# A change to a kernel

A Trainium2 kernel in raw Bass. Each change is traced through the code before it is run; then its result is given, and at the end why.

## The inputs

From the reference program:

~~~python
D_MODEL = 1024
BATCH = 1
SEQ = 1024
DEPTH = 2
PLE_DIM = 256
N_HEADS_DIFF = 4
DIFF_HEAD_DIM = 128
DIFF_HALF = DIFF_HEAD_DIM // 2
N_HEADS_FOX = 4
FOX_HEAD_DIM = 128
DIFF_W = N_HEADS_DIFF * DIFF_HEAD_DIM
FOX_W = N_HEADS_FOX * FOX_HEAD_DIM
MIX_W_EVEN = DIFF_W + FOX_W
EVEN_IN = 3 * DIFF_W + 3 * FOX_W + N_HEADS_FOX
Q_BLOCK = 128
GLA_HEADS = 4
GLA_DK = (D_MODEL // 2) // GLA_HEADS
GLA_DV = D_MODEL // GLA_HEADS
GLA_LOWRANK = 16
GLA_GATE_NORM = 16.0
GLA_CHUNK = 64
MIX_W_ODD = GLA_HEADS * GLA_DV
ODD_IN = 2 * GLA_HEADS * GLA_DK + 2 * GLA_HEADS * GLA_DV + GLA_LOWRANK
D_FF = 4 * D_MODEL
EPS = 1e-6
N_EVEN = (DEPTH + 1) // 2
N_ODD = DEPTH // 2
kernel_name = "hybrid_diff_fox_gla_trunk"
_drawn_inputs = setup_inputs
def setup_inputs(seed: int = 0) -> dict:
    key = jax.random.key(seed)
    ks = jax.random.split(key, 32)
    def nrm(k, shape, scale):
        return jax.random.normal(k, shape, jnp.float32) * scale
    def gain(k, shape):
        return 1.0 + 0.02 * jax.random.normal(k, shape, jnp.float32)
    return {
        "x": nrm(ks[0], (BATCH, SEQ, D_MODEL), 1.0),
        "p": nrm(ks[1], (DEPTH, BATCH, SEQ, PLE_DIM), 1.0),
        "norm_mix": gain(ks[2], (DEPTH, D_MODEL)),
        "norm_mlp": gain(ks[3], (DEPTH, D_MODEL)),
        "norm_ple": gain(ks[4], (DEPTH, D_MODEL)),
        "norm_final": gain(ks[5], (D_MODEL,)),
        "even_w_in": nrm(ks[6], (N_EVEN, D_MODEL, EVEN_IN), D_MODEL ** -0.5),
        "even_b_f": jax.random.uniform(ks[7], (N_EVEN, N_HEADS_FOX), jnp.float32, 1.0, 4.0),
        "lam_q1": nrm(ks[8], (N_EVEN, DIFF_HALF), 0.1),
        "lam_k1": nrm(ks[9], (N_EVEN, DIFF_HALF), 0.1),
        "lam_q2": nrm(ks[10], (N_EVEN, DIFF_HALF), 0.1),
        "lam_k2": nrm(ks[11], (N_EVEN, DIFF_HALF), 0.1),
        "diff_subln": gain(ks[12], (N_EVEN, DIFF_HEAD_DIM)),
        "even_w_o": nrm(ks[13], (N_EVEN, MIX_W_EVEN, D_MODEL), MIX_W_EVEN ** -0.5),
        "odd_w_in": nrm(ks[14], (N_ODD, D_MODEL, ODD_IN), D_MODEL ** -0.5),
        "odd_w_gk": nrm(ks[15], (N_ODD, GLA_LOWRANK, GLA_HEADS * GLA_DK), GLA_LOWRANK ** -0.5),
        "odd_b_gk": nrm(ks[16], (N_ODD, GLA_HEADS * GLA_DK), 0.1),
        "gla_onorm": gain(ks[17], (N_ODD, GLA_DV)),
        "odd_w_o": nrm(ks[18], (N_ODD, MIX_W_ODD, D_MODEL), MIX_W_ODD ** -0.5),
        "w_up": nrm(ks[19], (DEPTH, D_MODEL, D_FF), D_MODEL ** -0.5),
        "w_down": nrm(ks[20], (DEPTH, D_FF, D_MODEL), D_FF ** -0.5),
        "w_ple_gate": nrm(ks[21], (DEPTH, D_MODEL, D_MODEL), D_MODEL ** -0.5),
        "w_ple_proj": nrm(ks[22], (DEPTH, PLE_DIM, D_MODEL), PLE_DIM ** -0.5),
    }
def setup_inputs(seed=0):
    import zlib
    import numpy as np
    out = dict(_drawn_inputs(seed))
    spreads = {}
    factors = {'norm_ple': 49.634,
     'norm_final': 7.282,
     'lam_k1': 8.0,
     'lam_q2': 8.0,
     'diff_subln': 5.114,
     'odd_b_gk': 3.101,
     'gla_onorm': 30.901,
     'norm_mlp': 2.786}
    for name, (base, spread) in spreads.items():
        noise = np.random.default_rng([zlib.crc32(name.encode()), seed]).standard_normal(out[name].shape)
        drawn = base * np.exp(spread * noise) if base else spread * noise
        out[name] = __import__('jax').numpy.asarray(drawn.astype(out[name].dtype))
    for name, factor in factors.items():
        out[name] = (out[name] * factor).astype(out[name].dtype)
    return out
~~~

## The kernel

This version passes the check below. Parts that the changes do not touch are left out, as marked.

~~~python
from contextlib import ExitStack
import concourse.bass as bass
from concourse import mybir
from concourse.alu_op_type import AluOpType as ALU
F32 = mybir.dt.float32
F32R = mybir.dt.float32r
I32 = mybir.dt.int32
ACT = mybir.ActivationFunctionType
AX = mybir.AxisListType.X
ds = bass.ds
P = 128
D = 1024
SEQ = 1024
KT = D // P
# ... lines 15 to 21 stand in the diff
DK = 128
DV = 256
LOWRANK = 16
# ... lines 25 to 30 left out
LOW_ROW = 32
GATE_ROWS = LOW_ROW + DIFF_HEADS
# ... lines 33 to 39 stand in the diff
GROUPS = [1 if i < 4 else 2 for i in range(NQT)]
GROUPS_HEAD = sum(GROUPS)
class Share:
    def __init__(self, counts, units):
        left = KT * units - sum(counts)
        assert left >= 0, left
# ... lines 46 to 59 left out
class Idx:
# ... lines 61 to 66 left out
    def times(self, m):
        return Idx(self.c * m, [(k * m, r) for k, r in self.terms])
# ... lines 69 to 74 left out
    def at(self, add=0):
        v = self.c + add
        for k, r in self.terms:
            v = r * k + v
        return v
    def cols(self, n, scale=None, add=0):
        s = self.times(n if scale is None else scale)
        return ds(s.at(add), n)
class Chain:
    def __init__(self, eng, sem):
        self.eng, self.sem, self.base, self.n = eng, sem, Idx(0), 0
# ... lines 86 to 92 left out
    def leave(self, iterations, steps):
        assert self.n == steps, (self.n, steps)
        base, n = self.saved
# ... lines 96 to 116 stand in the diff
    with ctx:
        def overlay(*groups):
# ... lines 119 to 128 left out
        def sem(name):
            return ctx.enter_context(nc.semaphore(name))
# ... lines 131 to 138 stand in the diff
             ("pt_hi", [P, NQT, 256], F32R), ("pt_lo", [P, NQT, 256], F32R),
             ("v_t", [P, SEQ], F32), ("c_row", [P, SEQ], F32),
             ("q_raw", [P, SEQ], F32), ("k_raw", [P, SEQ], F32)],
            [("o_below", [P, 7, SEQ], F32), ("lmask_built", [P, 8, P], F32)],
            [("o_raw1", [P, KT, SEQ], F32),
             ("dec", [P, SEQ], F32), ("lev", [P, SEQ], F32), ("att", [P, SEQ], F32),
# ... lines 145 to 147 left out
        b_hi, b_lo, o_raw, pt_hi, pt_lo = m["b_hi"], m["b_lo"], m["o_raw"], m["pt_hi"], m["pt_lo"]
# ... lines 149 to 162 left out
        wraw = sb("wraw", [P, 2, KT, P])
        whi = sb("whi", [P, 2, KT, P], F32R)
        wlo = sb("wlo", [P, 2, KT, P], F32R)
        rstd = sb("rstd", [P, SEQ])
        m = overlay([("sumsq", [P, 2, HALF], F32)],
                    [("q2_rest", [P, SEQ], F32R)])
        sumsq, q2_rest = m["sumsq"], m["q2_rest"]
        m = overlay([("zt", [P, 2, HALF], F32), ("zs", [P, 2, HALF], F32)],
                    [("cm", [P, SEQ], F32R), ("q1_rest", [P, SEQ], F32R)])
        zt, zs, cm, q1_rest = m["zt"], m["zs"], m["cm"], m["q1_rest"]
        ones = sb("ones", [P, P])
# ... lines 174 to 179 stand in the diff
        gcol = sb("gcol", [P, 7 * KT])
        colc = sb("colc", [P, 64])
# ... lines 182 to 193 left out
        EPSC = 60
        MARK = 50
# ... lines 196 to 201 stand in the diff
        x_hi_ready, x_lo_ready = sem("x_hi_ready"), sem("x_lo_ready")
        sq_ready, sq_added = sem("sq_ready"), sem("sq_added")
# ... lines 204 to 221 left out
        h_loaded = [sem("h_loaded0"), sem("h_loaded1")]
        h_spilled, p_loaded, out_stored = sem("h_spilled"), sem("p_loaded"), sem("out_stored")
# ... lines 224 to 229 stand in the diff
                                                         sem("lev_sum"), sem("lev_done"))
        ktok_in, ktok_sum, ktok_ready = sem("ktok_in"), sem("ktok_sum"), sem("ktok_ready")
# ... lines 232 to 242 left out
        def state_c(c):
# ... lines 244 to 249 stand in the diff
        def _(sp):
            def load_panel(p):
                if not (isinstance(p.at(), int) and p.at() < 2):
                    sp.wait_ge(w_lo_ready, p.at(-1))
                sp.dma_start(wraw[:, p.parity].rearrange("p k m -> p (k m)"),
                             panels[p.cols(1)].rearrange("a p n -> p (a n)")).then_inc(w_loaded[p.parity], 16)
            def load_panels(first, count):
                if count % 2:
                    load_panel(Idx(first))
                    first, count = first + 1, count - 1
                with sp.Fori(0, count // 2) as i:
                    for s in range(2):
                        load_panel(Idx(first + s, [(2, i)]))
            for layer, st in enumerate(PLAN):
# ... lines 264 to 283 left out
                def residual(o, first):
                    src = x_t if layer == 0 else h_dram
                    for s in range(2):
                        if not (first and layer == 0):
                            sp.wait_ge(h_loaded[s], (o.half() + 4 * layer).times(16).at())
                        sp.dma_start(h[:, (o + s).cols(1)].rearrange("p a n -> p (a n)"),
                                     src[(o + s).cols(1)].rearrange("a p n -> p (a n)")).then_inc(h_loaded[s], 16)
# ... lines 291 to 297 stand in the diff
                        sp.wait_ge(final_ready, (KT - FINAL_GP) * half + o + 2)
                    else:
                        sp.wait_ge(final_gp, FINAL_GP * half + o - (KT - FINAL_GP) + 2)
                    sp.dma_start(out_t[o:o + 2, :, half_cols(half)].rearrange("a p n -> p a n"),
                                 h[:, o:o + 2, half_cols(half)]).then_inc(out_stored, 16)
            sp.wait_ge(out_stored, 16 * KT)
        @block.tensor
        def _(pe):
            def product(out, hi_w, lo_w, hi_x, lo_x, start, stop):
                nc.tensor.matmul(out, hi_w, hi_x, start=start, stop=False, skip_group_check=True)
                nc.tensor.matmul(out, hi_w, lo_x, start=False, stop=False, skip_group_check=True)
                return nc.tensor.matmul(out, lo_w, hi_x, start=False, stop=stop, skip_group_check=True)
# ... lines 310 to 314 left out
            def unit(p, half, hi, lo, x_base=None, k_order=range(KT), places=range(KT), half_major=False):
# ... lines 316 to 321 left out
                for n in places:
# ... lines 323 to 325 left out
                    last = product(gemm_ps[:, half], whi[:, s, k], wlo[:, s, k],
# ... lines 327 to 329 left out
            def panel(p, hi, lo, x_base=None, norm=None, k_order=range(KT), begun=0, half_major=False):
                for half in range(2):
                    unit(p, half, hi, lo, x_base, k_order, range(begun, KT), half_major)
                    if norm is not None and half == 0:
                        norm_sums(norm)
# ... lines 335 to 342 left out
            def stage(p, count, hi, lo, x_base=None, norm=None, k_order=range(KT), begun=0, half_major=False):
                if x_base is not None:
                    for s in range(2):
                        first = s == 0
                        panel(p + s, hi, lo, x_base if first else None, norm if first else None,
                              k_order if first else range(KT), begun if first else 0, half_major)
                    p, count = p + 2, count - 2
                with pe.Fori(0, count // 2) as i:
                    for s in range(2):
                        panel(p + Idx(s, [(2, i)]), hi, lo)
# ... lines 353 to 443 left out
            def gla_head(hd, share, first, v_panel, following):
# ... lines 445 to 478 left out
                for c in range(NQT):
# ... lines 480 to 487 left out
                    for t in range(2):
                        out = s_ps[:, c % 2, t * P:(t + 1) * P]
                        last = nc.tensor.matmul(out, v_tok[:, c, t * P:(t + 1) * P], att[:, cs], start=True,
                                                stop=(c == 0))
                        if c >= 1:
                            last = nc.tensor.matmul(out, state_c(c - 1)[:, t * P:(t + 1) * P], q_dec[:, cs],
# ... lines 494 to 500 left out
                for half in range(2):
                    last = nc.tensor.matmul(s_ps[:, 0, half_cols(half)], ones[:], dec[:, half_cols(half)],
                                            start=True, stop=True)
                last.then_inc(on_sum, 1)
                fill(20)
            def rest_of_layer(layer):
# ... lines 507 to 522 stand in the diff
                    s = p % 2
                    pe.wait_ge(w_lo_ready, p + 1)
                    if j == 0:
                        pe.wait_ge(p_lo_ready, layer + 1)
# ... lines 527 to 529 left out
                    for e in range(2):
# ... lines 531 to 534 left out
                        for b in range(2):
                            for k in range(2):
                                o = k * HALF + (2 * e + b) * P
                                last = product(s_ps[:, 1 - e, half_cols(b)], wh[:, o:o + P], wl[:, o:o + P],
# ... lines 539 to 589 left out
        def _(gp):
# ... lines 591 to 648 left out
            for layer, st in enumerate(PLAN):
                if layer == 1:
                    gp.wait_ge(h_spilled, 16 * KT)
                    gp.wait_ge(x_lo_ready, st["x_mix"] + 16)
                    gp.wait_ge(masks_stored, 16)
                    gp.dma_start(lmask[:].rearrange("p a n -> p (a n)"), m_dram).then_inc(masks_loaded, 16)
                    with gp.Fori(0, GLA_HEADS) as hd:
# ... lines 656 to 661 stand in the diff
                def spill(o):
                    gp.wait_ge(h_ready, o.times(2).at(2))
                    gp.dma_start(h_dram[o.cols(1)].rearrange("a p n -> p (a n)"),
                                 h[:, o.cols(1)].rearrange("p a n -> p (a n)")).then_inc(h_spilled, 16)
                all_squares(st["norm"] + 3, spill if layer == 0 else None)
            for half in range(2):
                gp.wait_ge(norm_root, 2 * 6 + half + 1)
# ... lines 669 to 674 left out
        def _(act):
            steps = Chain(act, a_step)
            A = nc.scalar.activation
            eps = colc[:, EPSC:EPSC + 1]
            def w_hi(p):
                if p.at() is not None and isinstance(p.at(), int) and p.at() >= PANELS:
                    return
                act.wait_ge(w_loaded[p.parity], p.half().times(16).at(16))
                if not (isinstance(p.at(), int) and p.at() < 2):
                    act.wait_ge(unit_ready, p.times(2).at(-2))
                A(whi[:, p.parity], wraw[:, p.parity], ACT.Copy).then_inc(w_hi_ready, 1)
            def finish(n, o, half, next_hi):
                a = o.times(2) + (16 * n + half)
                src = h[:, o.cols(1), half_cols(half)].rearrange("p a n -> p (a n)")
                if not (isinstance(a.at(), int) and a.at() < 2):
                    act.wait_ge(sq_added, a.at(-1))
                A(zs[:, half], src, ACT.Square).then_inc(sq_ready, 1)
                if next_hi is not None:
                    A(next_hi[:, o.cols(1), half_cols(half)].rearrange("p a n -> p (a n)"), src, ACT.Copy,
                      scale=gcol[:, o.cols(1, add=KT * n)]).then_inc(x_hi_ready, 1)
# ... lines 695 to 805 left out
            def gla_head(hd, share, first, following):
# ... lines 807 to 831 left out
                for t, dst in enumerate((dec, lev)):
                    last = A(dst[:], o_raw1[:, (hd.times(2) + t).cols(1)].rearrange("p a n -> p (a n)"), ACT.Square)
# ... lines 834 to 842 left out
            def pairs(count, body):
                with act.Fori(0, count // 2) as i:
                    for s in range(2):
                        body(Idx(s, [(2, i)]))
            def rest_of_layer(layer):
                st = PLAN[layer]
                def wo(o):
                    for half in range(2):
                        act.wait_ge(unit_free, (o + st["wo"]).times(2).at(half + 1))
                        finish(st["norm"] + 1, o, half, b_hi)
# ... lines 853 to 878 stand in the diff
                def sigmoid(p, o, half):
                    act.wait_ge(unit_free, p.times(2).at(half + 1))
                    act.wait_ge(sq_added, (o.times(2) + (16 * (st["norm"] + 3) + half)).at(-1))
                    A(zs[:, half], zt[:, half], ACT.Sigmoid).then_inc(sig_ready, 1)
                def finish_gated(o, half):
                    act.wait_ge(h_ready, o.times(2).at(16 * layer + half + 1))
# ... lines 885 to 964 left out
        def _(dve):
            steps = Chain(dve, v_step)
            V = nc.vector
            def w_lo(p):
                if isinstance(p.at(), int) and p.at() >= PANELS:
                    return
                dve.wait_ge(w_hi_ready, p.at(1))
                V.tensor_tensor(wlo[:, p.parity], wraw[:, p.parity], whi[:, p.parity],
                                ALU.subtract).then_inc(w_lo_ready, 1)
            def tile_of(t, o, half):
                return t[:, o.cols(1), half_cols(half)].rearrange("p a n -> p (a n)")
            def split_lo(n, o, half, x, hi, lo):
                dve.wait_ge(x_hi_ready, x.at(1))
                V.scalar_tensor_tensor(tile_of(lo, o, half), tile_of(h, o, half), gcol[:, o.cols(1, add=KT * n)],
                                       tile_of(hi, o, half), ALU.mult, ALU.subtract).then_inc(x_lo_ready, 1)
            def norm_scale(n):
                dve.wait_ge(norm_root, 2 * n + 2)
            def bank(half, rows=P):
                return gemm_ps[0:rows, half]
# ... lines 984 to 1166 left out
            def gla_head(hd, share, first, following):
# ... lines 1168 to 1248 left out
                for t in range(2):
                    o = o_raw1[:, (hd.times(2) + t).cols(1)].rearrange("p a n -> p (a n)")
                    last = V.tensor_tensor(o, o, dec[:], ALU.mult)
                steps.link(last)
                take(len(share.counts))
            def pairs(count, body, links=0):
                with dve.Fori(0, count // 2) as i:
                    steps.enter(i, links)
                    for s in range(2):
                        body(Idx(s, [(2, i)]))
                    steps.leave(count // 2, links)
            def rest_of_layer(layer):
                st = PLAN[layer]
                def wo(o):
                    for half in range(2):
                        u = (o + st["wo"]).times(2) + half
                        if half == 0:
                            dve.wait_ge(h_loaded[o.parity], (o.half() + 4 * layer).times(16).at(16))
                        dve.wait_ge(unit_ready, u.at(1))
                        V.tensor_tensor(tile_of(h, o, half), bank(half), tile_of(h, o, half),
                                        ALU.add).then_inc(unit_free, 1)
                        split_lo(st["norm"] + 1, o, half, o.times(2) + (st["x_mlp"] + half), b_hi, b_lo)
# ... lines 1271 to 1301 stand in the diff
                norm_scale(n - 1)
                def gate_in(p, half):
                    dve.wait_ge(unit_ready, p.times(2).at(half + 1))
                    V.tensor_tensor(zt[:, half], bank(half), rstd[:, half_cols(half)], ALU.mult).then_inc(unit_free, 1)
# ... lines 1306 to 1435 left out
def kernel(**inputs):
# ... lines 1437 to 1439 left out
    a = {k: np.asarray(v) for k, v in inputs.items()}
    def panel(w):
        k, n = w.shape
        return w.reshape(k // P, P, n // P, P).transpose(2, 1, 0, 3).reshape(n // P, P, -1)
    def padded(w):
# ... lines 1445 to 1455 stand in the diff
    even, odd = a["even_w_in"][0], a["odd_w_in"][0]
    W = DIFF_HEADS * P
    cols = lambda w, c: panel(w[:, c:c + P])
    stream = [panel(padded(twice(even[:, 6 * W:])))]
# ... lines 1460 to 1467 left out
    def gate(hd):
        g = 4 * W + hd * DV
        return [cols(odd, g), cols(odd, g + P)]
    stream += vqk(0) + vqk(1) + gate(0) + vqk(2) + gate(1) + vqk(3) + gate(2) + gate(3)
    stream += layer_tail(a["odd_w_o"][0], 1)
    gains = [g for i in range(2) for g in (a["norm_mix"][i], a["norm_mlp"][i], a["norm_ple"][i])]
    arrays = {
# ... lines 1475 to 1480 stand in the diff
        "g_sub": a["diff_subln"].reshape(P, 1),
        "w_gk": a["odd_w_gk"][0],
        "b_gk": a["odd_b_gk"].reshape(GLA_HEADS, DK).T,
        "g_on": a["gla_onorm"].reshape(2, P).T,
# ... lines 1485 to 1490 left out
    args.append(nc.dram_tensor("out_t", [KT, P, SEQ], F32, kind="ExternalOutput").ap())
# ... lines 1492 to 1495 left out
~~~

## The check

Each version is built for the chip and then run in the instruction-level simulator with its race detector on. The run must end, and the outputs must be finite and agree with the reference within bounds. A version can fail by a data race, a semaphore race, a deadlock, NaN or inf, wrong values, a read of memory that it has not written, or a refusal by the build. The simulator fills memory that was never written with NaN and refuses most reads of bytes that still belong to an earlier tile.

## Change 1, to the kernel above

~~~diff
--- before.py
+++ after.py
@@ -15,7 +15,11 @@
 HALF = SEQ // 2
 NQT = SEQ // P
 FF = 4 * D
-CHUNKS = FF // D
+CHUNKS = FF // HALF
+UPS = HALF // P
+FOLDED = CHUNKS - 1
+PAIRS = KT // 2
+BLOCKS = 7
 HEADS = 8
 DIFF_HEADS = 4
 GLA_HEADS = 4
@@ -33,7 +37,7 @@
 SUB_LAG = DIFF_HEADS
 O_ORDER = [0, 1, 2, 4, 5, 6, 3, 7]
 PANELS_MIX = 1 + 3 * HEADS
-PANELS_MLP = 2 * KT * CHUNKS
+PANELS_MLP = UPS * CHUNKS + PAIRS
 PANELS_LAYER = PANELS_MIX + KT + PANELS_MLP + 4 + KT
 PANELS = 2 * PANELS_LAYER
 FINAL_GP = 2
@@ -96,21 +100,34 @@
         self.base, self.n = base, n + iterations * steps
 def plan_layer(layer):
     p0 = layer * PANELS_LAYER
-    x0 = layer * 128
+    x0 = layer * 64
     s = dict(mix=p0, heads=p0 + 1, wo=p0 + PANELS_MIX)
     s["mlp"] = s["wo"] + KT
+    s["down"] = s["mlp"] + UPS * CHUNKS
     s["gate"] = s["mlp"] + PANELS_MLP
     s["ple"] = s["gate"] + 1
     s["x_mix"] = x0
     s["x_o"] = x0 + 16
     s["x_mlp"] = x0 + 32
-    s["x_hid"] = x0 + 48
-    s["x_ple"] = x0 + 48 + 16 * CHUNKS
+    s["x_ple"] = x0 + 48
     s["norm"] = 3 * layer
-    assert s["x_ple"] + 16 == x0 + 128 and s["heads"] % 2 == s["wo"] % 2
+    assert s["x_ple"] + 16 == x0 + 64 and s["heads"] % 2 == s["wo"] % 2
     return s
 PLAN = [plan_layer(0), plan_layer(1)]
-def build_trunk(nc, x_t, p_t, panels, gains, b_f, lam_vec, g_sub, w_gk, b_gk, g_on, out_t):
+FOLD = [("A11", "B11", "A", True), ("S1", "T1", "D", True), ("A12", "B21", "A", False), ("S2", "T2", "B", True),
+        ("S3", "T3", "E", True), ("S4", "B22", "D", False), ("A22", "T4", "E", False)]
+W_BLOCK = [f[0] for f in FOLD]
+X_BLOCK = [f[1] for f in FOLD]
+A_RAW = {"A11": 0, "A12": 1, "A21": 2, "A22": 3}
+S_RAW = {"S1": 0, "S2": 1, "S3": 2, "S4": 3}
+X_RAW = {"B11": 0, "B21": 2, "B12": 4, "B22": 5, "T1": 3, "T2": 3, "T3": 4, "T4": 6}
+LOAN = {(0, 0): "B11", (0, 1): "B12", (1, 0): "B21", (1, 1): "B22"}
+SUMS_T1, SUMS_V, SUMS_T3, SUMS_T4 = 1, 2, 3, 4
+def folded_chunk(layer, c):
+    return layer * FOLDED + c
+def hid_base(layer, c):
+    return layer * (2 * BLOCKS * FOLDED + 2 * UPS) + 2 * BLOCKS * c
+def build_trunk(nc, x_t, p_t, panels, pairs, gains, b_f, lam_vec, g_sub, w_gk, b_gk, g_on, out_t):
     m_dram = nc.dram_tensor("level_masks", [P, 8 * P], F32, kind="Internal").ap()
     h_dram = nc.dram_tensor("h_spill", [KT, P, SEQ], F32, kind="Internal").ap()
     ctx = ExitStack()
@@ -131,8 +148,12 @@
         m = overlay(
             [("a_hi", [P, KT, SEQ], F32R), ("a_lo", [P, KT, SEQ], F32R)],
             [("p_raw", [P, 2, SEQ], F32), ("p_skip", [P, 6, SEQ], F32), ("pp", [P, KT, SEQ], F32)],
+            [("hid_hi", [P, BLOCKS, 2, HALF], F32R), ("hid_lo", [P, BLOCKS, 2, HALF], F32R),
+             ("w_sums", [P, 4, 2, P], F32), ("u3", [P, HALF], F32)],
+            [("hid_skip", [P, BLOCKS, 2, HALF], F32), ("hid_raw", [P, BLOCKS, 2, HALF], F32)],
         )
         a_hi, a_lo, p_raw, pp = m["a_hi"], m["a_lo"], m["p_raw"], m["pp"]
+        hid_hi, hid_lo, hid_raw, w_sums, u3 = m["hid_hi"], m["hid_lo"], m["hid_raw"], m["w_sums"], m["u3"]
         m = overlay(
             [("b_hi", [P, KT, SEQ], F32R), ("b_lo", [P, KT, SEQ], F32R)],
             [("o_raw", [P, KT, SEQ], F32),
@@ -174,6 +195,7 @@
         ident = sb("ident", [P, P])
         ident_r = sb("ident_r", [P, P], F32R)
         mask_f = zt[:, 0, 0:P]
+        m1, u2 = zs[:, 0], zs[:, 1]
         q_twice, q_rest, k_pair = (q_hi, q_lo), (q1_rest, q2_rest), (k_hi, k_lo)
         mask_r = sb("mask_r", [P, P], F32R)
         negones_r = sb("negones_r", [P, P], F32R)
@@ -196,6 +218,7 @@
         gemm_ps = ctx.enter_context(nc.psum_tensor("gemm_ps", [P, 2, HALF], F32))
         s_ps = ctx.enter_context(nc.psum_tensor("s_ps", [P, 2, SEQ], F32))
         to_ps = ctx.enter_context(nc.psum_tensor("to_ps", [P, SEQ], F32))
+        BANK = {"A": s_ps[:, 0, 0:HALF], "B": s_ps[:, 0, HALF:SEQ], "D": s_ps[:, 1, 0:HALF], "E": s_ps[:, 1, HALF:SEQ]}
         w_loaded = [sem("w_loaded0"), sem("w_loaded1")]
         w_hi_ready, w_lo_ready = sem("w_hi_ready"), sem("w_lo_ready")
         unit_ready, unit_free = sem("unit_ready"), sem("unit_free")
@@ -224,6 +247,13 @@
         p_hi_ready, p_lo_ready = sem("p_hi_ready"), sem("p_lo_ready")
         sig_ready, h_ready, o_gated = sem("sig_ready"), sem("h_ready"), sem("o_gated")
         final_ready, final_gp = sem("final_ready"), sem("final_gp")
+        pair_loaded = [sem("pair_loaded0"), sem("pair_loaded1")]
+        w_sums_ready, blk_hi_ready, blk_lo_ready = sem("w_sums_ready"), sem("blk_hi_ready"), sem("blk_lo_ready")
+        fold_done, m1_ready, fold_read, fold_added = (sem("fold_done"), sem("m1_ready"), sem("fold_read"),
+                                                      sem("fold_added"))
+        raw_ready, x_sums_ready, t2_ready = sem("raw_ready"), sem("x_sums_ready"), sem("t2_ready")
+        hid_hi_ready, hid_lo_ready = sem("hid_hi_ready"), sem("hid_lo_ready")
+        first_ready, first_free = sem("first_ready"), sem("first_free")
         gk_w, gk_sum, gk_in, gk_log = sem("gk_w"), sem("gk_sum"), sem("gk_in"), sem("gk_log")
         vtok_sum, vtok_ready = sem("vtok_sum"), sem("vtok_ready")
         dec_in, dec_exp, lev_ready, lev_sum, lev_done = (sem("dec_in"), sem("dec_exp"), sem("lev_ready"),
@@ -244,6 +274,11 @@
             return state[:, c % 2]
         def map_rows(mp):
             return slice(64 * mp, 64 * mp + 64)
+        def blk(t, layer, j):
+            return t[:, (PLAN[layer]["mlp"] + j // 4) % 2, (j % 4) * 2:(j % 4) * 2 + 2]
+        def raw_blk(layer, q, name):
+            i = A_RAW[name]
+            return wraw[:, (PLAN[layer]["mlp"] + q) % 2, 2 * i:2 * i + 2]
         def half_cols(half):
             return slice(half * HALF, (half + 1) * HALF)
         @block.sync
@@ -291,7 +326,24 @@
                 wo_and_residual(Idx(0), True)
                 with sp.Fori(1, KT // 2) as i:
                     wo_and_residual(Idx(0, [(2, i)]), False)
-                load_panels(st["mlp"], PANELS_MLP + 4 + KT)
+                for c in range(CHUNKS):
+                    for o in range(UPS):
+                        n = st["mlp"] + UPS * c + o
+                        if c and o < 2:
+                            sp.wait_ge(blk_lo_ready, BLOCKS * (PAIRS * folded_chunk(layer, c - 1) + 3 + o))
+                            sp.dma_start(wraw[:, n % 2].rearrange("p k m -> p (k m)"),
+                                         panels[n]).then_inc(w_loaded[n % 2], 16)
+                        else:
+                            load_panel(Idx(n))
+                    for q in range(PAIRS if c < FOLDED else 0):
+                        pair = PAIRS * folded_chunk(layer, c) + q
+                        if q < 2:
+                            sp.wait_ge(w_lo_ready, st["mlp"] + UPS * c + 2 + q + 1)
+                        else:
+                            sp.wait_ge(blk_lo_ready, BLOCKS * (pair - 1))
+                        sp.dma_start(wraw[:, (st["mlp"] + q) % 2].rearrange("p k m -> p (k m)"),
+                                     pairs[pair]).then_inc(pair_loaded[q % 2], 16)
+                load_panels(st["down"], PAIRS + 4 + KT)
             for half in range(2):
                 for o in range(0, KT, 2):
                     if o < KT - FINAL_GP:
@@ -507,16 +559,57 @@
                 st = PLAN[layer]
                 stage(Idx(st["wo"]), KT, a_hi, a_lo, Idx(st["x_o"]), k_order=O_ORDER if layer == 0 else range(KT), begun=KT - 1 if layer == 0 else 0,
                       half_major=layer == 1)
-                def ff_chunk(c, first):
-                    p = c.times(2 * KT) + st["mlp"]
-                    if first:
-                        stage(p, KT, b_hi, b_lo, Idx(st["x_mlp"]), st["norm"] + 1)
-                    else:
-                        stage(p, KT, b_hi, b_lo)
-                    stage(p + KT, KT, a_hi, a_lo, c.times(16) + st["x_hid"])
-                ff_chunk(Idx(0), True)
-                with pe.Fori(1, CHUNKS) as c:
-                    ff_chunk(Idx(0, [(1, c)]), False)
+                def folded_pair(c, q):
+                    pair = PAIRS * folded_chunk(layer, c) + q
+                    read = 6 * (pair - 1)
+                    for j, (_, _, bank, start) in enumerate(FOLD):
+                        pe.wait_ge(blk_lo_ready, BLOCKS * pair + j + 1)
+                        if j == 0 and pair:
+                            pe.wait_ge(fold_read, read + 2)
+                        if j == 1 and pair:
+                            pe.wait_ge(fold_read, read + 5)
+                        if j == 2:
+                            pe.wait_ge(m1_ready, pair + 1)
+                        if j == 4 and pair:
+                            pe.wait_ge(fold_read, read + 6)
+                        if j == 5:
+                            pe.wait_ge(fold_read, read + 6 + 1)
+                        if j == 6:
+                            pe.wait_ge(fold_read, read + 6 + 4)
+                        for kk in range(2):
+                            if q == 0 and (j == 0 or kk == 1):
+                                pe.wait_ge(hid_lo_ready, hid_base(layer, c) + BLOCKS * kk + j + 1)
+                            last = product(BANK[bank], blk(whi, layer, j)[:, kk], blk(wlo, layer, j)[:, kk],
+                                           hid_hi[:, j, kk], hid_lo[:, j, kk], start and kk == 0, kk == 1)
+                        last.then_inc(fold_done, 1)
+                def plain_pair(q):
+                    n, first = st["down"] + q, PAIRS * layer + q
+                    pe.wait_ge(w_lo_ready, n + 1)
+                    for i in range(2):
+                        for half in range(2):
+                            if i == 0 and q:
+                                pe.wait_ge(first_free, 2 * (first - 1) + half + 1)
+                            if i == 1:
+                                pe.wait_ge(unit_free, 2 * n + half - 1)
+                            out = gemm_ps[:, half] if i else to_ps[:, half_cols(half)]
+                            for o in range(UPS):
+                                kk, r = o // 2, o % 2
+                                if q == 0 and i == 0:
+                                    pe.wait_ge(hid_lo_ready, hid_base(layer, FOLDED) + 2 * o + half + 1)
+                                x, k = X_RAW[LOAN[r, half]], 2 * (2 * i + r) + kk
+                                last = product(out, whi[:, n % 2, k], wlo[:, n % 2, k], hid_hi[:, x, kk],
+                                               hid_lo[:, x, kk], o == 0, o == UPS - 1)
+                            last.then_inc(unit_ready if i else first_ready, 1)
+                for c in range(CHUNKS):
+                    for o in range(UPS):
+                        first = c == 0 and o == 0
+                        panel(Idx(st["mlp"] + UPS * c + o), b_hi, b_lo, Idx(st["x_mlp"]) if first else None,
+                              st["norm"] + 1 if first else None)
+                    for q in range(PAIRS):
+                        if c < FOLDED:
+                            folded_pair(c, q)
+                        else:
+                            plain_pair(q)
                 panel(Idx(st["gate"]), b_hi, b_lo, Idx(st["x_ple"]), st["norm"] + 2)
                 for j in range(4):
                     p = st["ple"] + j
@@ -656,6 +749,61 @@
                         gp.wait_ge(on_sq, hd + 1)
                         nc.gpsimd.tensor_tensor(dec[:], dec[:], lev[:], ALU.add).then_inc(on_added, 1)
                 all_squares(st["norm"] + 1)
+                def w_sum(c, q, name):
+                    pair = PAIRS * folded_chunk(layer, c) + q
+                    k = S_RAW[name]
+                    if name == "S1":
+                        gp.wait_ge(pair_loaded[q % 2], 16 * (2 * folded_chunk(layer, c) + q // 2 + 1))
+                    if pair:
+                        gp.wait_ge(blk_lo_ready, BLOCKS * (pair - 1) + W_BLOCK.index(name) + 1)
+                    a11, a12, a21, a22 = (raw_blk(layer, q, n) for n in ("A11", "A12", "A21", "A22"))
+                    if name in ("S2", "S4"):
+                        gp.wait_ge(w_sums_ready, 4 * pair + k)
+                    in0, in1, op = {"S1": (a21, a22, ALU.add), "S2": (w_sums[:, 0], a11, ALU.subtract),
+                                    "S3": (a11, a21, ALU.subtract), "S4": (a12, w_sums[:, 1], ALU.subtract)}[name]
+                    nc.gpsimd.tensor_tensor(w_sums[:, k], in0, in1, op).then_inc(w_sums_ready, 1)
+                def x_sum(c, kk, which):
+                    done = 8 * folded_chunk(layer, c) + 4 * kk
+                    raw = 2 * UPS * (CHUNKS * layer + c) + 4 * kk
+                    b11, b12, b21, b22 = (hid_raw[:, X_RAW[n], kk] for n in ("B11", "B12", "B21", "B22"))
+                    t1, v = hid_raw[:, X_RAW["T1"], kk], hid_raw[:, X_RAW["T4"], kk]
+                    gp.wait_ge(raw_ready, raw + {SUMS_T1: 2, SUMS_V: 3, SUMS_T3: 4, SUMS_T4: 4}[which])
+                    if which in (SUMS_V, SUMS_T4):
+                        gp.wait_ge(x_sums_ready, done + which - 1)
+                    out, in0, in1, op = {SUMS_T1: (t1, b12, b11, ALU.subtract), SUMS_V: (v, b21, t1, ALU.add),
+                                         SUMS_T3: (b12, b22, b12, ALU.subtract),
+                                         SUMS_T4: (v, v, b22, ALU.subtract)}[which]
+                    nc.gpsimd.tensor_tensor(out, in0, in1, op).then_inc(x_sums_ready, 1)
+                def fold_add(c, q, o, half, u, read):
+                    gp.wait_ge(fold_read, 6 * (PAIRS * folded_chunk(layer, c) + q) + read)
+                    out = h[:, 2 * q + o, half_cols(half)]
+                    nc.gpsimd.tensor_tensor(out, out, u, ALU.add).then_inc(fold_added, 1)
+                for c in range(FOLDED):
+                    x_sum(c, 0, SUMS_T1)
+                    x_sum(c, 0, SUMS_V)
+                    x_sum(c, 0, SUMS_T3)
+                    x_sum(c, 0, SUMS_T4)
+                    for name in S_RAW:
+                        w_sum(c, 0, name)
+                    x_sum(c, 1, SUMS_T1)
+                    x_sum(c, 1, SUMS_V)
+                    w_sum(c, 1, "S1")
+                    w_sum(c, 1, "S2")
+                    x_sum(c, 1, SUMS_T3)
+                    x_sum(c, 1, SUMS_T4)
+                    w_sum(c, 1, "S3")
+                    w_sum(c, 1, "S4")
+                    for q in range(PAIRS):
+                        if 1 <= q < PAIRS - 1:
+                            w_sum(c, q + 1, "S1")
+                        if q:
+                            fold_add(c, q - 1, 1, 0, u3[:], 6)
+                        if 1 <= q < PAIRS - 1:
+                            for name in ("S2", "S3", "S4"):
+                                w_sum(c, q + 1, name)
+                        fold_add(c, q, 1, 1, u3[:], 4)
+                        fold_add(c, q, 0, 1, u2, 5)
+                    fold_add(c, PAIRS - 1, 1, 0, u3[:], 6)
                 all_squares(st["norm"] + 2)
                 gp.wait_ge(unit_ready, 2 * st["gate"])
                 gp.dma_start(p_raw[:], p_t[layer].rearrange("k p n -> p k n")).then_inc(p_loaded, 16)
@@ -853,26 +1001,96 @@
                     w_hi(o + (st["wo"] + 2))
                 pairs(KT, wo)
                 norm_root_of(st["norm"] + 1)
-                def ff_chunk(c, last_chunk):
-                    p = c.times(2 * KT) + st["mlp"]
-                    def up(o):
+                def square(c, o, half):
+                    act.wait_ge(unit_free, 2 * (st["mlp"] + UPS * c + o) + half + 1)
+                    name, kk = LOAN[o % 2, half], o // 2
+                    if c == FOLDED or name in ("B11", "B21"):
+                        x = X_RAW[name] if c == FOLDED else X_BLOCK.index(name)
+                        A(hid_hi[:, x, kk], zt[:, half], ACT.Square).then_inc(hid_hi_ready, 1)
+                    A(hid_raw[:, X_RAW[name], kk], zt[:, half], ACT.Square).then_inc(raw_ready, 1)
+                def block_hi(c, kk, name):
+                    done = 8 * folded_chunk(layer, c) + 4 * kk
+                    if name == "T1":
+                        act.wait_ge(x_sums_ready, done + SUMS_T1)
+                    if name == "T2":
+                        act.wait_ge(t2_ready, 2 * folded_chunk(layer, c) + kk + 1)
+                    if name == "T3":
+                        act.wait_ge(x_sums_ready, done + SUMS_T3)
+                    if name == "B22":
+                        act.wait_ge(raw_ready, 2 * UPS * (CHUNKS * layer + c) + 4 * kk + 4)
+                    if name == "T4":
+                        act.wait_ge(x_sums_ready, done + SUMS_T4)
+                    A(hid_hi[:, X_BLOCK.index(name), kk], hid_raw[:, X_RAW[name], kk],
+                      ACT.Copy).then_inc(hid_hi_ready, 1)
+                def w_blk_hi(c, q, j):
+                    pair, name = PAIRS * folded_chunk(layer, c) + q, W_BLOCK[j]
+                    if name == "A11":
+                        act.wait_ge(pair_loaded[q % 2], 16 * (2 * folded_chunk(layer, c) + q // 2 + 1))
+                    if name in S_RAW:
+                        act.wait_ge(w_sums_ready, 4 * pair + S_RAW[name] + 1)
+                    if q:
+                        act.wait_ge(fold_done, BLOCKS * (pair - 1) + j + 1)
+                    else:
+                        act.wait_ge(unit_ready, 2 * (st["mlp"] + UPS * c + 2 + j // 4) + 2)
+                    src = w_sums[:, S_RAW[name]] if name in S_RAW else raw_blk(layer, q, name)
+                    A(blk(whi, layer, j), src, ACT.Copy).then_inc(blk_hi_ready, 1)
+                def copy_m1(c, q):
+                    pair = PAIRS * folded_chunk(layer, c) + q
+                    act.wait_ge(fold_done, BLOCKS * pair + 1)
+                    if pair:
+                        act.wait_ge(fold_read, 6 * (pair - 1) + 3)
+                    A(m1, BANK["A"], ACT.Copy).then_inc(m1_ready, 1)
+                def next_up(c, o):
+                    pair = PAIRS * folded_chunk(layer, c) + PAIRS - 1
+                    act.wait_ge(fold_done, BLOCKS * pair + (4 if o == 0 else BLOCKS))
+                    w_hi(Idx(st["mlp"] + UPS * (c + 1) + o))
+                for c in range(FOLDED):
+                    n = st["mlp"] + UPS * c
+                    square(c, 0, 0)
+                    square(c, 0, 1)
+                    w_hi(Idx(n + 2))
+                    block_hi(c, 0, "T1")
+                    square(c, 1, 0)
+                    square(c, 1, 1)
+                    w_hi(Idx(n + 3))
+                    for name in ("T2", "T3", "B22", "T4"):
+                        block_hi(c, 0, name)
+                    square(c, 2, 0)
+                    square(c, 2, 1)
+                    block_hi(c, 1, "T1")
+                    for j in range(4):
+                        w_blk_hi(c, 0, j)
+                    square(c, 3, 0)
+                    square(c, 3, 1)
+                    copy_m1(c, 0)
+                    block_hi(c, 1, "T2")
+                    block_hi(c, 1, "T3")
+                    block_hi(c, 1, "B22")
+                    w_blk_hi(c, 0, 4)
+                    block_hi(c, 1, "T4")
+                    w_blk_hi(c, 0, 5)
+                    w_blk_hi(c, 0, 6)
+                    for q in range(PAIRS):
+                        if q:
+                            copy_m1(c, q)
+                        for j in range(BLOCKS if q < PAIRS - 1 else 0):
+                            w_blk_hi(c, q + 1, j)
+                    next_up(c, 0)
+                    next_up(c, 1)
+                n = st["mlp"] + UPS * FOLDED
+                for o in range(UPS):
+                    square(FOLDED, o, 0)
+                    square(FOLDED, o, 1)
+                    w_hi(Idx(n + o + 2))
+                for q in range(PAIRS):
+                    for i in range(2):
                         for half in range(2):
-                            act.wait_ge(unit_free, (p + o).times(2).at(half + 1))
-                            A(zs[:, half], zt[:, half], ACT.Square)
-                            A(a_hi[:, o.cols(1), half_cols(half)].rearrange("p a n -> p (a n)"), zt[:, half],
-                              ACT.Square).then_inc(x_hi_ready, 1)
-                        w_hi(p + (o + 2))
-                    def down(o):
-                        if last_chunk:
-                            for half in range(2):
-                                act.wait_ge(unit_free, (p + (o + KT)).times(2).at(half + 1))
-                                finish(st["norm"] + 2, o, half, b_hi)
-                        w_hi(p + (o + KT + 2))
-                    pairs(KT, up)
-                    pairs(KT, down)
-                with act.Fori(0, CHUNKS - 1) as c:
-                    ff_chunk(Idx(0, [(1, c)]), False)
-                ff_chunk(Idx(CHUNKS - 1), True)
+                            if i == 0:
+                                act.wait_ge(first_free, 2 * (PAIRS * layer + q) + half + 1)
+                            else:
+                                act.wait_ge(unit_free, 2 * (st["down"] + q) + half + 1)
+                            finish(st["norm"] + 2, Idx(2 * q + i), half, b_hi)
+                    w_hi(Idx(st["down"] + q + 2))
                 act.wait_ge(p_loaded, 16 * (layer + 1))
                 A(a_hi[:, 4:6], p_raw[:], ACT.Copy).then_inc(p_hi_ready, 1)
                 norm_root_of(st["norm"] + 2)
@@ -1271,31 +1489,131 @@
                     w_lo(o + (st["wo"] + 2))
                 pairs(KT, wo)
                 norm_scale(st["norm"] + 1)
-                def ff_chunk(c, last_chunk):
-                    p = c.times(2 * KT) + st["mlp"]
-                    x = c.times(16) + st["x_hid"]
-                    def up(o):
+                def relu(c, o, half):
+                    n, raw = st["mlp"] + UPS * c + o, 2 * UPS * (CHUNKS * layer + c) + 2 * (o - 1) + half + 1
+                    if raw > 0:
+                        dve.wait_ge(raw_ready, raw)
+                    dve.wait_ge(unit_ready, 2 * n + half + 1)
+                    V.scalar_tensor_tensor(zt[:, half], bank(half), 0.0, rstd[:, half_cols(half)], ALU.max,
+                                           ALU.mult).then_inc(unit_free, 1)
+                def make_t2(c, kk):
+                    f = folded_chunk(layer, c)
+                    dve.wait_ge(raw_ready, 2 * UPS * (CHUNKS * layer + c) + 4 * kk + 4)
+                    dve.wait_ge(x_sums_ready, 8 * f + 4 * kk + SUMS_V)
+                    t = hid_raw[:, X_RAW["T2"], kk]
+                    V.tensor_tensor(t, hid_raw[:, X_RAW["B22"], kk], t, ALU.subtract).then_inc(t2_ready, 1)
+                def block_lo(c, kk, name):
+                    j, sums = X_BLOCK.index(name), 8 * folded_chunk(layer, c) + 4 * kk
+                    if name == "B11":
+                        dve.wait_ge(x_sums_ready, sums + SUMS_T1)
+                    if name == "B21":
+                        dve.wait_ge(x_sums_ready, sums + SUMS_V)
+                    if name == "B22":
+                        dve.wait_ge(x_sums_ready, sums + SUMS_T4)
+                    dve.wait_ge(hid_hi_ready, hid_base(layer, c) + BLOCKS * kk + j + 1)
+                    V.tensor_tensor(hid_lo[:, j, kk], hid_raw[:, X_RAW[name], kk], hid_hi[:, j, kk],
+                                    ALU.subtract).then_inc(hid_lo_ready, 1)
+                def w_blk_lo(c, q, j):
+                    pair, name = PAIRS * folded_chunk(layer, c) + q, W_BLOCK[j]
+                    dve.wait_ge(blk_hi_ready, BLOCKS * pair + j + 1)
+                    src = w_sums[:, S_RAW[name]] if name in S_RAW else raw_blk(layer, q, name)
+                    V.tensor_tensor(blk(wlo, layer, j), src, blk(whi, layer, j),
+                                    ALU.subtract).then_inc(blk_lo_ready, 1)
+                def add_bank(c, q, j, o, half):
+                    pair = PAIRS * folded_chunk(layer, c) + q
+                    dve.wait_ge(fold_done, BLOCKS * pair + j + 1)
+                    out = h[:, 2 * q + o, half_cols(half)]
+                    V.tensor_tensor(out, BANK[FOLD[j][2]], out, ALU.add).then_inc(fold_read, 1)
+                def make_u2(c, q):
+                    pair = PAIRS * folded_chunk(layer, c) + q
+                    dve.wait_ge(fold_done, BLOCKS * pair + 4)
+                    dve.wait_ge(m1_ready, pair + 1)
+                    if pair:
+                        dve.wait_ge(fold_added, 3 * (pair - 1) + 2)
+                    V.tensor_tensor(u2, BANK["B"], m1, ALU.add).then_inc(fold_read, 1)
+                def make_u3(c, q):
+                    pair = PAIRS * folded_chunk(layer, c) + q
+                    dve.wait_ge(fold_done, BLOCKS * pair + 5)
+                    dve.wait_ge(fold_read, 6 * pair + 3)
+                    if pair:
+                        dve.wait_ge(fold_added, 3 * (pair - 1) + 3)
+                    V.tensor_tensor(u3[:], BANK["E"], u2, ALU.add).then_inc(fold_read, 1)
+                for c in range(FOLDED):
+                    n = st["mlp"] + UPS * c
+                    relu(c, 0, 0)
+                    relu(c, 0, 1)
+                    w_lo(Idx(n + 2))
+                    relu(c, 1, 0)
+                    block_lo(c, 0, "B11")
+                    block_lo(c, 0, "T1")
+                    relu(c, 1, 1)
+                    w_lo(Idx(n + 3))
+                    block_lo(c, 0, "B21")
+                    make_t2(c, 0)
+                    block_lo(c, 0, "T2")
+                    block_lo(c, 0, "T3")
+                    relu(c, 2, 0)
+                    block_lo(c, 0, "B22")
+                    block_lo(c, 0, "T4")
+                    relu(c, 2, 1)
+                    for j in range(4):
+                        w_blk_lo(c, 0, j)
+                    relu(c, 3, 0)
+                    block_lo(c, 1, "B11")
+                    block_lo(c, 1, "T1")
+                    block_lo(c, 1, "B21")
+                    relu(c, 3, 1)
+                    make_t2(c, 1)
+                    block_lo(c, 1, "T2")
+                    for q in range(PAIRS):
+                        later = [lambda j=j: w_blk_lo(c, q + 1, j) for j in range(BLOCKS)]
+                        if q == PAIRS - 1:
+                            later = [lambda: None] * 3 + [lambda: w_lo(Idx(n + UPS))] + [lambda: None] * 3
+                        add_bank(c, q, 1, 1, 1)
+                        later[0]()
+                        if q == 0:
+                            block_lo(c, 1, "T3")
+                        add_bank(c, q, 2, 0, 0)
+                        later[1]()
+                        if q == 0:
+                            block_lo(c, 1, "B22")
+                            w_blk_lo(c, 0, 4)
+                        make_u2(c, q)
+                        later[2]()
+                        if q == 0:
+                            block_lo(c, 1, "T4")
+                            w_blk_lo(c, 0, 5)
+                            w_blk_lo(c, 0, 6)
+                        make_u3(c, q)
+                        later[3]()
+                        add_bank(c, q, 5, 0, 1)
+                        later[4]()
+                        add_bank(c, q, 6, 1, 0)
+                        later[5]()
+                        later[6]()
+                    w_lo(Idx(n + UPS + 1))
+                for o in range(UPS):
+                    for half in range(2):
+                        relu(FOLDED, o, half)
+                        x, kk = X_RAW[LOAN[o % 2, half]], o // 2
+                        dve.wait_ge(hid_hi_ready, hid_base(layer, FOLDED) + 2 * o + half + 1)
+                        dve.wait_ge(raw_ready, 2 * UPS * (CHUNKS * layer + FOLDED) + 2 * o + half + 1)
+                        V.tensor_tensor(hid_lo[:, x, kk], hid_raw[:, x, kk], hid_hi[:, x, kk],
+                                        ALU.subtract).then_inc(hid_lo_ready, 1)
+                    w_lo(Idx(st["mlp"] + UPS * FOLDED + o + 2))
+                dve.wait_ge(fold_added, 3 * PAIRS * folded_chunk(layer, FOLDED))
+                for q in range(PAIRS):
+                    for i in range(2):
                         for half in range(2):
-                            dve.wait_ge(unit_ready, (p + o).times(2).at(half + 1))
-                            V.scalar_tensor_tensor(zt[:, half], bank(half), 0.0, rstd[:, half_cols(half)], ALU.max,
-                                                   ALU.mult).then_inc(unit_free, 1)
-                            dve.wait_ge(x_hi_ready, (x + o.times(2)).at(half + 1))
-                            V.tensor_tensor(tile_of(a_lo, o, half), zs[:, half], tile_of(a_hi, o, half),
-                                            ALU.subtract).then_inc(x_lo_ready, 1)
-                        w_lo(p + (o + 2))
-                    def down(o):
-                        for half in range(2):
-                            dve.wait_ge(unit_ready, (p + (o + KT)).times(2).at(half + 1))
-                            V.tensor_tensor(tile_of(h, o, half), bank(half), tile_of(h, o, half),
-                                            ALU.add).then_inc(unit_free, 1)
-                            if last_chunk:
-                                split_lo(st["norm"] + 2, o, half, o.times(2) + (st["x_ple"] + half), b_hi, b_lo)
-                        w_lo(p + (o + KT + 2))
-                    pairs(KT, up)
-                    pairs(KT, down)
-                with dve.Fori(0, CHUNKS - 1) as c:
-                    ff_chunk(Idx(0, [(1, c)]), False)
-                ff_chunk(Idx(CHUNKS - 1), True)
+                            o, out = Idx(2 * q + i), h[:, 2 * q + i, half_cols(half)]
+                            if i == 0:
+                                dve.wait_ge(first_ready, 2 * (PAIRS * layer + q) + half + 1)
+                                V.tensor_tensor(out, to_ps[:, half_cols(half)], out, ALU.add).then_inc(first_free, 1)
+                            else:
+                                dve.wait_ge(unit_ready, 2 * (st["down"] + q) + half + 1)
+                                V.tensor_tensor(out, bank(half), out, ALU.add).then_inc(unit_free, 1)
+                            split_lo(st["norm"] + 2, o, half, Idx(4 * q + 2 * i + half + st["x_ple"]), b_hi, b_lo)
+                    w_lo(Idx(st["down"] + q + 2))
                 n = st["norm"] + 3
                 dve.wait_ge(p_hi_ready, layer + 1)
                 V.tensor_tensor(a_hi[:, 6:8], p_raw[:], a_hi[:, 4:6], ALU.subtract).then_inc(p_lo_ready, 1)
@@ -1445,11 +1763,12 @@
         return np.concatenate([w, np.zeros((w.shape[0], P - w.shape[1]), w.dtype)], axis=1)
     def twice(w):
         return np.concatenate([w, np.zeros((w.shape[0], LOW_ROW - w.shape[1]), w.dtype), w], axis=1)
+    def down_pairs(w):
+        t = w.reshape(-1, 2, 2, P, PAIRS, 2, P).transpose(0, 4, 3, 5, 2, 1, 6)
+        return t.reshape(-1, P, D)
     def layer_tail(w_o, i):
         up, down = a["w_up"][i], a["w_down"][i]
-        parts = [panel(w_o)]
-        for c in range(CHUNKS):
-            parts += [panel(up[:, c * D:(c + 1) * D]), panel(down[c * D:(c + 1) * D])]
+        parts = [panel(w_o), panel(up), down_pairs(down[FOLDED * HALF:])]
         proj = a["w_ple_proj"][i].reshape(2, P, 2, HALF).transpose(2, 1, 0, 3).reshape(2, P, -1)
         gate = panel(a["w_ple_gate"][i])
         return parts + [gate[:1], proj, proj, gate[1:]]
@@ -1475,6 +1794,7 @@
         "x_t": a["x"][0].T.reshape(KT, P, SEQ),
         "p_t": a["p"][:, 0].transpose(0, 2, 1).reshape(2, 2, P, SEQ),
         "panels": np.concatenate(stream),
+        "pairs": np.concatenate([down_pairs(a["w_down"][i][:FOLDED * HALF]) for i in range(2)]),
         "gains": np.stack(gains + [a["norm_final"]]).reshape(7 * KT, P).T,
         "b_f": twice(a["even_b_f"].reshape(1, DIFF_HEADS)).T,
         "lam_vec": np.concatenate([a["lam_q1"], a["lam_k1"], a["lam_q2"], a["lam_k2"]]),
~~~

### Trace

1. The diff in order.
 - Constants: `CHUNKS` becomes 8 and `UPS` 4; `FOLDED` = 7, `PAIRS` = 4, `BLOCKS` = 7. `PANELS_MLP` = 36.
 - `plan_layer`: x bases shrink to 64 per layer; `down` is added.
 - Tables: `FOLD`, `X_RAW`, `LOAN`, `S_RAW`, and the DRAM input `pairs`.
 - SBUF: `hid_hi`, `hid_lo`, `w_sums`, `u3`, `hid_raw` join the `a_hi`/`a_lo` overlay; `m1`, `u2` name `zs`.
 - PSUM: `BANK` A, B, D, E are the four banks of `s_ps`; `to_ps` serves the last chunk.
 - Semaphores: `pair_loaded`, `w_sums_ready`, `blk_hi_ready`, `blk_lo_ready`, the `fold_*` group, `raw_ready`, `x_sums_ready`, `t2_ready`, `hid_*`, `first_*`.
 - Sync, PE, GpSimd, ACT and DVE: new MLP schedules replace `ff_chunk`.
 - Host: `down_pairs` and `pairs`.

2. Overlay size. The old group holds `a_hi` + `a_lo` = 2 × 8 × 4096 = 65536 bytes per partition. The hi/lo group takes 2 × 7 × 2 × 2048 = 57344, plus `w_sums` 4 × 2 × 512 = 4096, plus `u3` 2048: 63488. The raw group takes 57344. Growth is zero.

3. Panel counts. `UPS * CHUNKS` = 32 up panels; the last chunk gives 4 down pairs, and 32 + 4 = 36. `layer_tail` appends `panel(up)` of 32 and `down_pairs` of one 512-row chunk, 4 entries. The index i*4 + r*2 + kk agrees with `A_RAW` = 2i + r and with `2 * (2 * i + r) + kk`. `pairs` has 2 × 28 entries and the highest index is 4 × 13 + 3 = 55. This closes.

4. Engine legality. GpSimd touches only SBUF: `wraw`, `w_sums`, `hid_raw`, `h`, `u2`, `u3`. DVE's bank adds take one PSUM input each: `add_bank` has one bank and `h`, `make_u2` has B and `m1`, `make_u3` has E and `u2`. This meets the one-PSUM-input rule of the Trainium skill's page "PSUM — Partial Sum Buffer". Each bank is 512 fp32.

5. Bank reuse. DVE increments `fold_read` in the order D, A, B, E, D, E. PE's j = 0 of the next pair waits for +2, j = 1 for +5 (which also covers B at +3), j = 4 for +6, j = 5 for this pair's 1, and j = 6 for this pair's 4. `copy_m1` reads A after `fold_done` 1, and j = 2 waits `m1_ready`. Bank reuse is ordered.

6. Does the block algebra close? GpSimd forms S1 = A21+A22, S2 = S1−A11, S3 = A11−A21, S4 = A12−S2. The x side gives T1 = B12−B11, T2 = B22−T1, T3 = B22−B12, T4 = B21+T1−B22.
 - (0,0): A11·B11 + A12·B21, right.
 - (1,1): S1·T1 + u3, with u3 = A11·B11 + S2·T2 + S3·T3, right.
 - (0,1): bank D = S1·T1 + S4·B22, plus u2, right.
 - (1,0): needs u3 + A22·T4. `("A22", "T4", "E", False)` passes start False, so E still holds S3·T3 and the product accumulates onto it. `add_bank(c, q, 6, 1, 0)` adds S3·T3 + A22·T4, then `fold_add(c, q, 1, 0, u3[:], 6)` adds u3, which already contains S3·T3.
 
 Could the written bits be cleared between j = 4 and j = 6? Only j = 5 runs between, on bank D, another 2 KiB bank, so they stay set. The (1,0) block receives S3·T3 twice: a value fault in every folded pair.

7. Counting `blk_lo_ready`. PE waits `blk_lo_ready >= BLOCKS * pair + j + 1`, which assumes increments in block order. On DVE for layer 0, c = 0, `for j in range(4): w_blk_lo(c, 0, j)` brings it to 4. The q = 0 trip then runs:
 - `add_bank(c, 0, 1, 1, 1)`
 - `later[0]()` = `w_blk_lo(0, 1, 0)`: count 5
 - `block_lo(c, 1, "T3")`
 - `add_bank(c, 0, 2, 0, 0)`
 - `later[1]()` = `w_blk_lo(0, 1, 1)`: count 6
 - `block_lo(c, 1, "B22")`
 - `w_blk_lo(c, 0, 4)`: count 7

 So counts 5 and 6 belong to pair 1's blocks 0 and 1, while pair 0's block 4 comes seventh.

8. Can DVE get past `later[0]()`? It waits `blk_hi_ready >= 8`. ACT reaches that increment after its seven pair-0 blocks. These need `w_sums_ready` up to 4 (all four pair-0 sums precede on GpSimd), `x_sums_ready` for the kk = 1 T4, and `unit_ready` of the up panels. GpSimd reaches the kk = 1 T3 and T4 sums after `w_sum(0, 1, "S1")` and `"S2"`, which wait for `blk_lo_ready` 2 and 4, both met. ACT's pair-1 block 0 then waits `pair_loaded[1]` and `fold_done` 1. No cycle; DVE proceeds.

9. Does another wait hold PE at j = 4 of pair 0? `if j == 4 and pair` is skipped for pair 0. The kk = 0 product waits only for `blk_lo_ready >= 5`, met by pair 1's block 0. The kk = 1 product adds `hid_lo_ready` 7 + 5 = 12, which is `block_lo(c, 1, "T3")`, also before `w_blk_lo(c, 0, 4)`. PE therefore reads `blk(wlo, 0, 4)`, columns 0:2 of the second `wlo` slot, with nothing ordering it against DVE's write of those bytes. What sits there is the low part of up panel n + 3.

10. The GpSimd side of the same count. `w_sum(0, 1, "S3")` waits `BLOCKS * 0 + 4 + 1` = 5 and writes `w_sums[:, 2]`. DVE's `w_blk_lo(0, 0, 4)` reads that S3 later in its queue. The wait is met by the wrong increment, so this overwrite is unordered with the read too.

11. Is it a semaphore race instead? All increments of `blk_lo_ready` come from DVE in queue order, so which increment meets each wait is fixed; the memory accesses are what lacks an order. Middle trips, q = 1 and 2, issue blocks 0 to 6 in order. The misordering recurs at q = 0 of each folded chunk.

12. Sync refills. The first two panels of a later chunk wait for 7 × (4·f + 3 + o): pair 2 complete for o = 0 and pair 3 for o = 1, matching slot parity. For q >= 2 the wait 7 × (pair − 1) is pair − 2 complete. These hold.

13. Weighing. Two faults stand: the doubled S3·T3, visible only when outputs are compared, and the unordered access to `wlo` block 4 and `w_sums` S3 in the first folded pair, present on every schedule and met first by the race detector. The forecast is a data race, with wrong values behind it.

Verdict before the run: it fails with a data race (chance of passing: 3 in 100).

### Result

The version failed with a data race.

~~~text
RaceCondition: Single-core race (core 0)
READ(wlo) without proper synchronization with prior op WRITE(wlo) which is DVE instruction #625, but this READ is only synchronized with DVE instructions through #620.
Prior Instruction I-20004 : DVE TensorTensor wait:S[blk_hi_ready]>=5 out=[dt.float32r@wlo_set:[[2048, 128], [1, 256]]] in=[dt.float32@w_sums_set+512:[[1024, 128], [1, 256]], dt.float32r@whi_set:[[2048, 128], [1, 256]]] op=AluOpType.subtract  update:S[blk_lo_ready]++1
Current Instruction I-4040 :  PE Matmult out=[dt.float32@s_ps_set+1536:[[2048, 128], [1, 512]]] in=[dt.float32r@hid_hi_set+4096:[[7168, 128], [1, 512]], dt.float32r@wlo_set:[[2048, 128], [1, 128]]] start_tensor_calc=False stop_tensor_calc=False tile_size=(128, 128) tile_position=(0, 0) 
~~~

## Trying a fix

Steps 7 and 9: DVE #620 is `later[0]()`, whose increment meets PE's wait for 5; #625 is `w_blk_lo(c, 0, 4)`, S3 at `w_sums_set+512`. Pair 0's blocks must precede pair 1's, which also mends step 10. Step 6's bank E needs a fresh start.

~~~diff
--- before.py
+++ after.py
@@ -116,5 +116,5 @@
 PLAN = [plan_layer(0), plan_layer(1)]
 FOLD = [("A11", "B11", "A", True), ("S1", "T1", "D", True), ("A12", "B21", "A", False), ("S2", "T2", "B", True),
-        ("S3", "T3", "E", True), ("S4", "B22", "D", False), ("A22", "T4", "E", False)]
+        ("S3", "T3", "E", True), ("S4", "B22", "D", False), ("A22", "T4", "E", True)]
 W_BLOCK = [f[0] for f in FOLD]
 X_BLOCK = [f[1] for f in FOLD]
@@ -1571,18 +1571,23 @@
                             later = [lambda: None] * 3 + [lambda: w_lo(Idx(n + UPS))] + [lambda: None] * 3
                         add_bank(c, q, 1, 1, 1)
-                        later[0]()
-                        if q == 0:
+                        if q:
+                            later[0]()
+                        else:
                             block_lo(c, 1, "T3")
                         add_bank(c, q, 2, 0, 0)
-                        later[1]()
-                        if q == 0:
+                        if q:
+                            later[1]()
+                        else:
                             block_lo(c, 1, "B22")
                             w_blk_lo(c, 0, 4)
                         make_u2(c, q)
-                        later[2]()
-                        if q == 0:
+                        if q:
+                            later[2]()
+                        else:
                             block_lo(c, 1, "T4")
                             w_blk_lo(c, 0, 5)
                             w_blk_lo(c, 0, 6)
+                            for j in range(3):
+                                later[j]()
                         make_u3(c, q)
                         later[3]()
~~~

Counts 5, 6 and 7 now belong to pair 0's blocks 4 to 6, so PE and GpSimd wait for the right writes. The delayed pair 1 blocks are needed only by pair 1, and the kk = 1 T3 and T4 sums precede the GpSimd waits, so no cycle is seen. PE's wait for `make_u3` already covers restarting bank E. A further race hidden behind the first, perhaps touching left-out lines, is the main risk. Chance of passing: 80 in 100.

The patched version passed the check.

The run confirms the reordered counts; the patched version was not run on a chip. The fault is cured, giving up only the early start of pair 1's blocks 0 to 2. "needed only by pair 1" is false: `w_sum(c, 2, "S1")`, a sum of pair 2, waits for pair 1's block 1. No run tested the bank E hunk alone, so its need rests on step 6's algebra.

## Why change 1 failed

The rule is in the code: a counted wait orders only the increments up to its value, so a wait for a block is right only if DVE's write of that block comes no later in its queue than the increment that brings the count to the waited value. A count taken from the block's position gives this while each pair's blocks are issued in block order and no block of a later pair is issued ahead of it. Before the change `w_lo` made one increment of `w_lo_ready` per panel, in panel order, and PE's wait for `p + 1` matched it.

A chip could be harmed too. The Trainium skill's page "Trainium Architecture — The Big Picture" says engines run in parallel and unsynchronized access to the same memory is a real hazard. PE could multiply by the low part of an up panel.

The trace in hindsight. The forecast before the first run was right. Step 7 decided it, and step 9 named the pair of accesses.

Step 9 is false in "the second `wlo` slot": `mlp` is 25 + 8 = 33 and (33 + 1) % 2 = 0, so it is slot 0, as the message's zero offset shows.

Step 12 is false in "These hold". Sync's wait before loading pair 2 is 7 × 1 = 7, and step 7's own count reaches 7 before `w_blk_lo(c, 0, 6)` reads raw A22 from the slot that the DMA refills. No run shows that race; the reordering in the patched version removes it.

Step 6's doubled S3·T3 follows from the code but no run shows it. The patched version does not have it, since A22·T4 now starts with True.

To carry over. When one semaphore counts blocks that a consumer awaits by position, list the producer's increments in issue order where two pairs interleave, and recheck every waiter on that count, DMA refills included.
